# A change to a kernel

A Trainium2 kernel in raw Bass. Each change is traced through the code before it is run; then its result is given, and at the end why.

## The inputs

From the reference program:

~~~python
D_MODEL = 1024
BATCH = 1
SEQ = 256
DEPTH = 1
A_HEADS = 4
A_DK = 128
A_DV = 128
A_W = A_HEADS * A_DK
A_CONV = 4
A_CHUNK = 64
B_CH = 512
B_KERNEL = 31
C_QHEADS = 8
C_KVHEADS = 2
C_HD = 64
C_QW = C_QHEADS * C_HD
C_KW = C_KVHEADS * C_HD
C_WINDOW = 128
REL_BUCKETS = 32
REL_MAX_DIST = 128
N_BRANCH = 3
N_EXPERTS = 32
TOP_K = 4
D_EXPERT = 1024
SWIGLU_LIMIT = 7.0
SWIGLU_ALPHA = 1.702
LN_EPS = 1e-5
RMS_EPS = 1e-6
DEEPNORM_ALPHA = (2 * DEPTH) ** 0.25
DEEPNORM_BETA = (8 * DEPTH) ** -0.25
IN_SPLITS = (A_W, A_W, A_W, A_W, A_HEADS, A_HEADS, 2 * B_CH, C_QW, C_KW, C_KW, N_BRANCH * D_MODEL)
N_IN = sum(IN_SPLITS)
kernel_name = "hybrid_deltanet_conformer_swa_moe"
F32 = jnp.float32
_drawn_inputs = setup_inputs
def setup_inputs(seed: int = 0) -> dict:
    key = jax.random.key(seed)
    ks = jax.random.split(key, 32)
    L, D, E, F = DEPTH, D_MODEL, N_EXPERTS, D_EXPERT
    nrm = lambda i, shape, scale: jax.random.normal(ks[i], shape, F32) * scale
    a_log = jnp.log(jax.random.uniform(ks[5], (L, A_HEADS), F32, 1.0, 16.0))
    dt = jnp.exp(jax.random.uniform(ks[6], (L, A_HEADS), F32, math.log(1e-3), math.log(1e-1)))
    a_dt_bias = dt + jnp.log(-jnp.expm1(-dt))
    return {
        "x": nrm(0, (BATCH, SEQ, D), 1.0),
        "ln_in_g": 1.0 + nrm(1, (D,), 0.02),
        "ln_in_b": nrm(2, (D,), 0.02),
        "rel_bias": nrm(3, (REL_BUCKETS, C_QHEADS), 0.5),
        "w_in": nrm(4, (L, D, N_IN), D ** -0.5),
        "a_conv_w": nrm(7, (L, A_CONV, 3 * A_W), A_CONV ** -0.5),
        "a_log": a_log,
        "a_dt_bias": a_dt_bias,
        "a_norm_g": 1.0 + nrm(8, (L, A_DV), 0.02),
        "w_a_out": nrm(9, (L, A_W, D), A_W ** -0.5 * DEEPNORM_BETA),
        "b_dw_w": nrm(10, (L, B_KERNEL, B_CH), B_KERNEL ** -0.5),
        "b_dw_b": nrm(11, (L, B_CH), 0.02),
        "b_ln_g": 1.0 + nrm(12, (L, B_CH), 0.02),
        "b_ln_b": nrm(13, (L, B_CH), 0.02),
        "w_b_out": nrm(14, (L, B_CH, D), B_CH ** -0.5 * DEEPNORM_BETA),
        "c_sinks": nrm(15, (L, C_QHEADS), 1.0),
        "w_c_out": nrm(16, (L, C_QW, D), C_QW ** -0.5 * DEEPNORM_BETA),
        "w_out": nrm(17, (L, D, D), D ** -0.5 * DEEPNORM_BETA),
        "ln1_g": 1.0 + nrm(18, (L, D), 0.02),
        "ln1_b": nrm(19, (L, D), 0.02),
        "w_router": nrm(20, (L, D, E), D ** -0.5),
        "b_router": nrm(21, (L, E), 0.01),
        "w1": nrm(22, (L, E, D, 2 * F), D ** -0.5),
        "b1": nrm(23, (L, E, 2 * F), 0.02),
        "w2": nrm(24, (L, E, F, D), F ** -0.5 * DEEPNORM_BETA),
        "b2": nrm(25, (L, E, D), 0.02),
        "ln2_g": 1.0 + nrm(26, (L, D), 0.02),
        "ln2_b": nrm(27, (L, D), 0.02),
    }
def setup_inputs(seed=0):
    import zlib
    import numpy as np
    out = dict(_drawn_inputs(seed))
    spreads = {}
    factors = {'rel_bias': 2.75,
     'a_log': 5.309,
     'a_norm_g': 21.361,
     'b_dw_b': 3.35,
     'b_ln_g': 18.666,
     'b_ln_b': 20.588,
     'c_sinks': 8.0,
     'b_router': 6.251,
     'b1': 8.0,
     'b2': 6.452,
     'ln2_g': 7.861,
     'ln2_b': 8.728}
    for name, (base, spread) in spreads.items():
        noise = np.random.default_rng([zlib.crc32(name.encode()), seed]).standard_normal(out[name].shape)
        drawn = base * np.exp(spread * noise) if base else spread * noise
        out[name] = __import__('jax').numpy.asarray(drawn.astype(out[name].dtype))
    for name, factor in factors.items():
        out[name] = (out[name] * factor).astype(out[name].dtype)
    return out
~~~

## The kernel

This version passes the check below. Parts that the changes do not touch are left out, as marked.

~~~python
import math
import numpy as np
import concourse.bass as bass
from concourse import mybir
from contextlib import ExitStack
P = 128
D = 1024
S = 256
DC = D // P
ST = S // P
AH = 4
CH = 64
NB = 4
KB = 31
KA = 4
NE = 32
F = 1024
W1C = 4
NARROW, WIDE = 64, 128
ALPHA = 2.0 ** 0.25
LEVELS = 6
QH, HD = 8, 64
O_AQ, O_AK, O_AV, O_AZ, O_AB, O_BV, O_BG, O_CQ, O_CK, O_G = 0, 512, 1024, 1536, 2048, 2056, 2568, 3080, 3592, 3848
N_IN = 6920
C_ID, C_TRI, C_SUF, C_STR, C_LVL = 0, 128, 256, 384, 512
C_TRI128 = C_LVL + LEVELS * P
C_ONES = C_TRI128 + P
C_IOTA1 = C_ONES + P
C_IOTA0 = C_IOTA1 + P
C_OH = C_IOTA0 + NE
C_I512 = C_OH + 384
C_I128 = C_I512 + P
N_C = C_I128 + P
H_ACW = 0
H_BW = H_ACW + 12 * KA
H_BB = H_BW + NB * KB
H_BG = H_BB + NB
H_BN = H_BG + NB
H_AN = H_BN + NB
N_H = H_AN + 1
R_ALOG, R_DT, R_SINK, R_BR = 0, 4, 8, 16
N_R = R_BR + NE
# ... lines 43 to 66 left out
    seen = (dist >= 0) & (dist < P)
# ... lines 68 to 71 left out
def mixer_jobs():
    jobs = [f"hT{t}{h}" for t in range(ST) for h in range(2)]
    jobs += ["relvec"]
    jobs += ["projBV0", "projBV1", "projBG0", "projBG1", "ab", "CK", "CV"]
    jobs += ["gcol", "grow0", "grow1", "brow0", "brow1"]
    jobs += ["projK0", "projK1", "projQ0", "projQ1", "ssK0", "ssK1", "projV0", "projV1", "projZ0", "ssQ0", "ssQ1"]
    jobs += ["kk0", "kk1", "ktok0", "ktok1", "projZ1", "qk0", "qk1", "vtok0", "vtok1", "projC0", "trT0", "trT1", "projC1"]
    fill = [f"projG{g}{h}" for g in range(6) for h in range(2)]
    attn = []
    for n in range(6):
        attn += [[f"sc{n}"], [f"pt{n}"], [f"pv{n}"]]
    attn = [attn[0], attn[3]] + [x for n in range(6) for x in ([attn[3 * n + 1]] + ([attn[3 * n + 6]] if n < 4 else []) + [attn[3 * n + 2]])]
    for l in range(1, LEVELS):
        jobs += [f"lp{l}0", f"lp{l}1"] + (fill[:1] if l == 3 else [])
        fill = fill[1:] if l == 3 else fill
        if l < LEVELS - 1:
            jobs += [f"lt{l}0", f"lt{l}1"]
        jobs += [f"lu{l}0", f"lu{l}1"] + fill[:1]
        fill = fill[1:]
    jobs += ["wT0", "wT1"]
    k = 0
    for n in range(4):
        jobs += [f"vn{n}"] + fill[:1]
        for x in attn[k:k + 2]:
            jobs += x
        k += 2
        if n == 1:
            jobs += ["bmean"]
        if n == 2:
            jobs += ["bvar"]
        jobs += [f"oT{n}"]
        if n < 3:
            jobs += [f"dS{n}"] + fill[1:2]
        fill = fill[2:]
        for x in attn[k:k + 2]:
            jobs += x
        k += 2
    rest = attn[k:]
    for x, y in zip(rest, ["yB0", "yB1", "yB2", "yB3"] + [None] * len(rest)):
        jobs += x + ([y] if y else [])
    jobs += [y for y in ("yB0", "yB1", "yB2", "yB3") if y not in jobs]
    assert not fill
    jobs += ["rms0", "rms1"]
    jobs += ["yC0", "yC1", "yC2", "yC3", "yA0", "yA1", "yA2", "yA3"]
    jobs += ["mix00", "mix01", "mix10", "mix11"]
    for t in range(ST):
        jobs += [f"h1T{t}0", f"h1T{t}1", f"router{t}"]
    jobs += ["rank", "count", "combT"]
    return jobs
JOBS = mixer_jobs()
BANK = {name: n % 8 for n, name in enumerate(JOBS)}
FILL = {name: n // 8 + 1 for n, name in enumerate(JOBS)}
TILES = ["BV", "BG", "M", "K", "Q", "V", "Z", "C", "G0", "G1", "G2", "G3", "G4", "G5", "WB", "WC", "WA", "WO0", "WO1"]
TILE = {name: n for n, name in enumerate(TILES)}
LAST_JOB = {"BV": "projBV1", "BG": "projBG1", "M": "CV", "K": "projK1", "Q": "projQ1", "V": "projV1", "Z": "projZ1",
            "C": "projC1", "WB": "yB3", "WC": "yC3", "WA": "yA3", "WO0": "mix10", "WO1": "mix11"}
LAST_JOB.update({f"G{g}": f"projG{g}1" for g in range(6)})
NT = len(TILES)
def build(nc, x, lnp, rel, w_in, wa, wb, wc, wo, chan, rows, w_router, w1, b1, w2, b2, cst, out):
    f32, i32, u32 = mybir.dt.float32, mybir.dt.int32, mybir.dt.uint32
    ALU, ACT, AX = mybir.AluOpType, mybir.ActivationFunctionType, mybir.AxisListType
    ctx = ExitStack()
    with ctx:
        def sb(name, shape, dt=f32):
            return ctx.enter_context(nc.sbuf_tensor(name, shape, dt))
        def sem(name):
            return ctx.enter_context(nc.semaphore(name))
        w1s = sb("w1s", [P, W1C, 4096])
        w2s = sb("w2s", [P, 2, 4096])
        consts = sb("consts", [P, N_C])
        chp = sb("chp", [P, N_H])
        rowp = sb("rowp", [P, N_R])
        lngb = sb("lngb", [P, 2, D])
        h = sb("h", [P, ST, D])
        gh = sb("gh", [P, 32, S])
        gates = gh[:, 0:24, :]
        hT = gh[:, 24:32, :]
        w2x = gh[:, :, :].rearrange("p a b -> p (a b)").rearrange("p (q c) -> p q c", q=2)
        arena = sb("arena", [P, 13, 1024])
# ... lines 151 to 154 left out
        def a4(k, n=4):
            return arena[:, k, :].rearrange("p (n c) -> p n c", n=n)
        def w2v(k, n=4):
            return w2s[:, k // 4, (k % 4) * 1024:(k % 4 + 1) * 1024].rearrange("p (n c) -> p n c", n=n)
# ... lines 159 to 177 left out
        bias = w2s[:, 1, 0:2048].rearrange("p (h k) -> p h k", h=8)
        ssc = w2s[:, 1, 2048:3072].rearrange("p (n k) -> p n k", n=2)
        pts = w2s[:, 1, 3072:4096].rearrange("p (n k) -> p n k", n=2)
        wT = at
        oaT = tm
        ocT = kT
        vn = arena[:, 2, 0:512].rearrange("p (n c) -> p n c", n=AH)
# ... lines 185 to 207 left out
        def col(a, b):
            return small[:, a:b]
# ... lines 210 to 232 left out
        rel_d = nc.dram_tensor("relative_vector", (8, P, 384), f32)
        rel_toep = bass.AP(rel_d.ap().tensor, 127, [[383, P], [P * 384, 8], [1, 256]])
        bk = [ctx.enter_context(nc.psum_tensor(f"bank{b}", [P, 512], f32))[:, :] for b in range(8)]
# ... lines 236 to 239 left out
        x_in = [sem(f"x_in{t}") for t in range(ST)]
        params_in, wr_in = sem("params_in"), sem("wr_in")
        ln_in = [sem(f"ln_in{k}") for k in range(3)]
        tile_in = [sem(f"tile_in{k}") for k in range(W1C)]
        w2_in = [[sem(f"w2_in{par}{q}") for q in range(2)] for par in range(2)]
        rel_out, rel_in, store = sem("rel_out"), sem("rel_in"), sem("stored")
        dve_step, act_step, pool_step = sem("dve_step"), sem("act_step"), sem("pool_step")
        names = ("pad_zero relvec_sb ln_used var_ready sd_ready h_ready hT_ready bvin bgate bglu conv_in conv_out silu_done "
                 "sq_ready l2_sd l2_ready beta_ready aa_ready expu g_ready ealog_rd gcs_ready egc_ready eg_ready "
                 "brow_ready dmin dexp dt_ready at_ready qk_ready kb_ready vb_ready mst_ready t_ready u_ready p1_ready "
                 "qd_ready z_ready cq_ready ck_ready cv_ready gates_ready bconv bcent bsq bsd bnorm bsilu wT_ready vn_ready oT_ready st_ready "
# ... lines 251 to 254 left out
        sm = {n: sem(n) for n in names}
        def wait_fill(eng, job):
            eng.wait_ge(filled[BANK[job]], FILL[job])
        block = ctx.enter_context(nc.Block())
        @block.sync
        def _(sp):
            for t in range(ST):
                sp.dma_start(h[:, t, :], x[t * P:(t + 1) * P, :]).then_inc(x_in[t], 16)
            def load_ln(k):
                sp.dma_start(lngb[:, :, :], bass.AP(lnp.tensor, 2 * D * k, [[0, P], [D, 2], [1, D]])).then_inc(ln_in[k], 16)
            load_ln(0)
            sp.dma_start(consts[:, :], cst).then_inc(params_in, 16)
            sp.dma_start(chp[:, :], chan).then_inc(params_in, 16)
            sp.dma_start(rowp[:, :], bass.AP(rows.tensor, 0, [[0, P], [1, N_R]])).then_inc(params_in, 16)
            sp.dma_start(relw[0:32, :], rel).then_inc(params_in, 16)
            def load_tile(name):
                n = TILE[name]
                if n >= W1C:
                    wait_fill(sp, LAST_JOB[TILES[n - W1C]])
                s = n % W1C
                v8 = w1s[:, s, :].rearrange("p (k c) -> p k c", k=DC)
                v4 = w1s[:, s, :].rearrange("p (k c) -> p k c", k=4)
                def cols(a, b):
                    return w_in[:, a:b].rearrange("(k p) c -> p k c", p=P)
                if name == "M":
                    sp.dma_start(v8[:, :, 0:8], cols(O_AB, O_AB + 8)).then_inc(tile_in[s], 16)
                    sp.dma_start(v8[:, :, 128:384], cols(O_CK, O_CK + 256)).then_inc(tile_in[s], 16)
                elif name in ("WA", "WB"):
                    src = wa if name == "WA" else wb
                    sp.dma_start(v4, src.rearrange("(k p) c -> p k c", p=P)).then_inc(tile_in[s], 16)
                elif name == "WC":
                    for g in range(2):
                        sp.dma_start(v4[64 * g:64 * g + 64, :, :],
                                     wc[256 * g:256 * g + 256, :].rearrange("(j c) n -> c j n", c=64)).then_inc(tile_in[s], 16)
                elif name in ("WO0", "WO1"):
                    c = 512 * int(name[2])
                    sp.dma_start(v8, wo[:, c:c + 512].rearrange("(k p) c -> p k c", p=P)).then_inc(tile_in[s], 16)
                elif name == "C":
                    dst = w1s[:, s, :].rearrange("p (k j g c) -> p k g j c", k=DC, j=4, g=2)
                    for k in range(DC):
                        for g in range(2):
                            sp.dma_start(dst[:, k, g], w_in[k * P:(k + 1) * P, O_CQ + 256 * g:O_CQ + 256 * g + 256]
                                         .rearrange("p (j c) -> p j c", j=4)).then_inc(tile_in[s], 16)
                else:
                    base = {"BV": O_BV, "BG": O_BG, "K": O_AK, "Q": O_AQ, "V": O_AV, "Z": O_AZ}.get(name)
                    if base is None:
                        base = O_G + 512 * int(name[1])
                    sp.dma_start(v8, cols(base, base + 512)).then_inc(tile_in[s], 16)
            for n, name in enumerate(TILES):
                load_tile(name)
                if n == 4:
                    sp.wait_ge(sm["relvec_sb"], 1)
                    sp.dma_start(rel_d[:, :, :], relv.rearrange("h (o c) -> h o c", o=1).broadcast_to([8, P, 384])).then_inc(rel_out, 16)
                    sp.wait_ge(rel_out, 16)
                    sp.dma_start(bias, rel_toep).then_inc(rel_in, 16)
            def load_w1(e, j):
                s = (NT + j) % W1C
                src = w1[e, 256 * j:256 * j + 256, :] if isinstance(e, int) else \
                    w1[bass.ds(e, 1), 256 * j:256 * j + 256, :].rearrange("o d c -> (o d) c")
                sp.dma_start(w1s[:, s, :].rearrange("p (k c) -> p k c", k=2), src.rearrange("(k p) c -> p k c", p=P)).then_inc(tile_in[s], 16)
            def load_w2(e, par, q):
                dst = (w2s, w2x)[par][:, q, :].rearrange("p (k c) -> p k c", k=4)
                src = w2[e, 512 * q:512 * q + 512, :] if isinstance(e, int) else \
                    w2[bass.ds(e, 1), 512 * q:512 * q + 512, :].rearrange("o d c -> (o d) c")
                sp.dma_start(dst, src.rearrange("(k p) c -> p k c", p=P)).then_inc(w2_in[par][q], 16)
            sp.wait_ge(sm["mixer_done"], 2)
            load_ln(1)
# ... lines 322 to 324 left out
            for j in range(W1C):
                wait_fill(sp, LAST_JOB[TILES[NT - W1C + j]])
                load_w1(0, j)
            load_w2(0, 0, 0)
            load_w2(0, 0, 1)
            sp.wait_ge(sm["ln_used"], 2)
            load_ln(2)
            sp.wait_ge(sm["mask_ready"], 1)
# ... lines 333 to 335 left out
            def window_before(e):
                return sp.value_load(tab_i[0:1, bass.ds(e + 2 * NE, 1)], min_val=0, max_val=2 * NE)
            def load_first(e):
                last = window_before(e)
                for j in range(W1C):
                    sp.wait_ge(sm["w1_used"], last * 4 + (j + 1))
                    load_w1(e, j)
# ... lines 343 to 352 left out
            for t in range(ST):
                sp.wait_ge(sm["h_ready"], 2 * ST + t + 1)
                sp.dma_start(out[t * P:(t + 1) * P, :], h[:, t, :]).then_inc(store, 16)
            sp.wait_ge(store, 16 * ST)
        @block.gpsimd
        def _(pool):
            pool.wait_ge(params_in, 64)
            pool.wait_ge(sm["at_ready"], 2)
            wait_fill(pool, "vtok1")
            for l in range(1, LEVELS):
                if l > 1:
                    wait_fill(pool, f"lp{l - 1}1")
                m = consts[:, C_LVL + l * P:C_LVL + (l + 1) * P].rearrange("p (o c) -> p o c", o=1).broadcast_to([P, 8, P])
                pool.tensor_tensor(mst, at, m, ALU.mult).then_inc(sm["mst_ready"], 1)
        @block.scalar
        def _(act):
            def drain(job, ins):
                ins.then_inc(drained[BANK[job]], 1)
            def bank(job):
                wait_fill(act, job)
                return bk[BANK[job]]
            n_act = [0]
            def link(ins):
                n_act[0] += 1
                ins.then_inc(act_step, 1)
                act.wait_ge(act_step, n_act[0])
            A = nc.scalar.activation
            act.wait_ge(sm["pad_zero"], 1)
            for t in range(ST):
                act.wait_ge(sm["var_ready"], t + 1)
                A(rstd[:, t:t + 1], mv[:, t, 1:2], ACT.Sqrt, bias=eps5).then_inc(sm["sd_ready"], 1)
            for t in range(ST):
                for hh in range(2):
                    j = f"hT{t}{hh}"
                    link(A(hT[:, 4 * hh:4 * hh + 4, t * P:(t + 1) * P], bank(j).rearrange("p (k c) -> p k c", k=4), ACT.Copy))
                    act.sem_inc(drained[BANK[j]], 1)
                    act.sem_inc(sm["hT_ready"], 1)
            j = "relvec"
            link(A(relv, bank(j)[0:8, 0:384], ACT.Copy))
            act.sem_inc(drained[BANK[j]], 1)
            act.sem_inc(sm["relvec_sb"], 1)
            def proj(job, dst, func=ACT.Copy):
                drain(job, A(dst, bank(job).rearrange("p (n c) -> p n c", n=2), func))
            proj("projBV0", bv[:, 0:2, KB - 1:])
            proj("projBV1", bv[:, 2:4, KB - 1:])
            proj("projBG0", bacc[:, 0:2, :], ACT.Sigmoid)
            j = "projBG1"
            link(A(bacc[:, 2:4, :], bank(j).rearrange("p (n c) -> p n c", n=2), ACT.Sigmoid))
            act.sem_inc(drained[BANK[j]], 1)
            act.sem_inc(sm["bgate"], 1)
            j = "ab"
# ... lines 404 to 429 left out
            def conv_in(x_):
                for hh in range(2):
                    j = f"proj{x_}{hh}"
                    link(A(convin[:, base[x_] + 2 * hh:base[x_] + 2 * hh + 2, KA - 1:], bank(j).rearrange("p (n c) -> p n c", n=2), ACT.Copy))
                    act.sem_inc(drained[BANK[j]], 1)
                act.sem_inc(sm["conv_in"], 1)
            def silu(x_, n):
                act.wait_ge(sm["conv_out"], n)
                link(A(dstT[x_], dstT[x_], ACT.Silu))
                act.sem_inc(sm["silu_done"], 1)
            def l2(x_, n):
                if n > 1:
                    wait_fill(act, "ssK1")
                link(A(sq, dstT[x_], ACT.Square))
                act.sem_inc(sm["sq_ready"], 1)
            def l2_root(x_):
                for hh in range(2):
                    j = f"ss{x_}{hh}"
                    link(A(sq[:, 2 * hh:2 * hh + 2, :], bank(j).rearrange("p (n c) -> p n c", n=2), ACT.Sqrt, bias=eps6))
                    act.sem_inc(drained[BANK[j]], 1)
                act.sem_inc(sm["l2_sd"], 1)
# ... lines 451 to 458 left out
            l2("Q", 2)
            l2_root("Q")
            def gate_z(hh):
                drain(f"projZ{hh}", A(az[:, 2 * hh:2 * hh + 2, :], bank(f"projZ{hh}").rearrange("p (n c) -> p n c", n=2), ACT.Silu))
            gate_z(0)
            silu("V", 3)
            gate_z(1)
            for hh in range(2):
                j = f"projC{hh}"
                link(A(cq[:, 2 * hh:2 * hh + 2, :], bank(j).rearrange("p (n c) -> p n c", n=2), ACT.Copy))
                act.sem_inc(drained[BANK[j]], 1)
            act.sem_inc(sm["cq_ready"], 1)
            def gate(job):
                k = 4 * int(job[5]) + 2 * int(job[6])
                drain(job, A(gates[:, k:k + 2, :], bank(job).rearrange("p (n c) -> p n c", n=2), ACT.Sigmoid))
            def level_p(job):
                t = int(job[3])
                link(A(p1[:, 4 * t:4 * t + 4, :], bank(job).rearrange("p (n c) -> p n c", n=4), ACT.Copy))
                act.sem_inc(drained[BANK[job]], 1)
                act.sem_inc(sm["p1_ready"], 1)
            def w_t(job):
                t = int(job[2])
                link(A(wT[:, 4 * t:4 * t + 4, :], bank(job).rearrange("p (n c) -> p n c", n=4), ACT.Copy, scale=-1.0))
                act.sem_inc(drained[BANK[job]], 1)
                act.sem_inc(sm["wT_ready"], 1)
            def v_new(job):
                r = 64 * (int(job[2]) % 2)
                link(A(vn[r:r + 64, :, :], bank(job)[r:r + 64, :].rearrange("p (n c) -> p n c", n=4), ACT.Copy))
                act.sem_inc(drained[BANK[job]], 1)
                act.sem_inc(sm["vn_ready"], 1)
            def o_t(job):
                n = int(job[2])
                link(A(oaT.rearrange("p a b -> p (a b)").rearrange("p (n c) -> p n c", n=4)[:, :, n * CH:(n + 1) * CH],
                       bank(job)[:, 0:256].rearrange("p (n c) -> p n c", n=4), ACT.Copy))
                act.sem_inc(drained[BANK[job]], 1)
                act.sem_inc(sm["oT_ready"], 1)
            def softmax(n):
                heads, keys = (4, 128) if n < 2 else (2, 256)
                act.wait_ge(sm["ssc_ready"], n + 1)
                for k in range(heads):
                    hd = 4 * n + k if n < 2 else 2 * (n - 2) + k
                    A(ssc[:, n % 2, k * keys:(k + 1) * keys], ssc[:, n % 2, k * keys:(k + 1) * keys], ACT.Exp,
                      bias=mxx[:, n, k:k + 1], accum_out=smx[:, n, k:k + 1])
                    ins = A(esk[:, n, k:k + 1], rowp[:, R_SINK + hd:R_SINK + hd + 1], ACT.Exp, bias=mxx[:, n, k:k + 1])
                ins.then_inc(sm["pexp"], 1)
            def p_t(job):
                n = int(job[2])
                link(A(pts[:, n % 2, :], bank(job), ACT.Copy))
                act.sem_inc(drained[BANK[job]], 1)
                act.sem_inc(sm["pt_ready"], 1)
            def p_v(job):
                n = int(job[2])
                g, j0, nh, q0 = (n, 0, 4, 0) if n < 2 else ((n - 2) // 2, 2 * (n % 2), 2, P)
                r = 64 * g
                link(A(ocT[r:r + 64, j0:j0 + nh, q0:q0 + P], bank(job)[r:r + 64, 0:nh * P].rearrange("p (n c) -> p n c", n=nh), ACT.Copy))
                act.sem_inc(drained[BANK[job]], 1)
                act.sem_inc(sm["oc_ready"], 1)
            def b_var(job):
                drain(job, A(tmpb, bank(job)[:, 0:256], ACT.Sqrt, bias=eps5))
                act.wait_ge(drained[BANK[job]], FILL[job])
                act.sem_inc(sm["bsd"], 1)
                act.wait_ge(sm["bnorm"], 1)
                for c in range(NB):
                    ins = A(bacc[:, c, :], bacc[:, c, :], ACT.Silu, bias=chp[:, H_BN + c:H_BN + c + 1], scale=chp[:, H_BG + c:H_BG + c + 1])
                ins.then_inc(sm["bsilu"], 1)
            def b_square(job):
                act.wait_ge(sm["bcent"], 1)
                A(bv[:, :, 0:S], bacc, ACT.Square).then_inc(sm["bsq"], 1)
# ... lines 527 to 592 left out
        def _(dve):
            V = nc.vector
            n_dve = [0]
            def link(ins):
                n_dve[0] += 1
                ins.then_inc(dve_step, 1)
                dve.wait_ge(dve_step, n_dve[0])
            def signal(ins, *sems):
                link(ins)
                for s in sems:
                    dve.sem_inc(s, 1)
            def bank(job):
                wait_fill(dve, job)
                return bk[BANK[job]]
            def layer_norm(k, t):
                for q in range(2):
                    V.bn_stats(stats[:, t, q, :], h[:, t, 512 * q:512 * q + 512]).then_inc(dve_step, 1)
                    n_dve[0] += 1
                dve.wait_ge(dve_step, n_dve[0])
                V.bn_aggr(mv[:, t, :], stats[:, t, :, :].rearrange("p a b -> p (a b)")).then_inc(sm["var_ready"], 1)
                dve.wait_ge(ln_in[k], 16)
                dve.wait_ge(sm["sd_ready"], ST * k + t + 1)
                link(V.reciprocal(rstd[:, t:t + 1], rstd[:, t:t + 1]))
                link(V.tensor_scalar(h[:, t, :], h[:, t, :], mv[:, t, 0:1], rstd[:, t:t + 1], ALU.subtract, ALU.mult))
                link(V.tensor_tensor(h[:, t, :], h[:, t, :], lngb[:, 0, :], ALU.mult))
                signal(V.tensor_tensor(h[:, t, :], h[:, t, :], lngb[:, 1, :], ALU.add), sm["h_ready"])
                if t == ST - 1:
                    dve.sem_inc(sm["ln_used"], 1)
# ... lines 621 to 625 left out
            for t in range(ST):
                dve.wait_ge(x_in[t], 16)
                layer_norm(0, t)
            signal(V.memset(bv[:, :, 0:KB - 1], 0.0))
            dve.wait_ge(params_in, 64)
            dve.wait_ge(sm["bgate"], 1)
            link(V.tensor_tensor(bv[:, :, KB - 1:], bv[:, :, KB - 1:], bacc, ALU.mult))
            dve.wait_ge(sm["beta_ready"], 1)
# ... lines 634 to 679 left out
                dve.sem_inc(sm["conv_out"], 1)
            def l2(dstT, n, scale):
                dve.wait_ge(sm["l2_sd"], n)
                link(V.reciprocal(sq, sq))
                signal(V.scalar_tensor_tensor(dstT, dstT, scale, sq, ALU.mult, ALU.mult), sm["l2_ready"])
# ... lines 685 to 696 left out
                signal(V.tensor_tensor(at[:, 4 * t:4 * t + 4, :], at[:, 4 * t:4 * t + 4, :], dt_[:, 4 * t:4 * t + 4, :], ALU.mult), sm["at_ready"])
# ... lines 698 to 724 left out
            def conv_b(count):
                for k, c in taps[done[0]:done[0] + count]:
                    w = chp[:, H_BW + c * KB + k:H_BW + c * KB + k + 1]
                    if k == 0:
                        V.tensor_scalar(bacc[:, c, :], bv[:, c, 0:S], w, chp[:, H_BB + c:H_BB + c + 1], ALU.mult, ALU.add).then_inc(sem_conv, 1)
                    else:
                        dve.wait_ge(sem_conv, done[0] - 3)
                        V.scalar_tensor_tensor(bacc[:, c, :], bv[:, c, k:k + S], w, bacc[:, c, :], ALU.mult, ALU.add).then_inc(sem_conv, 1)
                    done[0] += 1
            def level(job, buf, ready):
                t = int(job[3])
                v = buf[:, 4 * t:4 * t + 4, :]
                signal(V.tensor_tensor(v, v, bank(job).rearrange("p (n c) -> p n c", n=4), ALU.subtract), drained[BANK[job]], sm[ready])
# ... lines 738 to 756 left out
            def state(n):
                job = f"dS{n}"
                t, r = n // 2, n % 2
                if n == 0:
                    signal(V.tensor_copy(st, bank(job).rearrange("p (n c) -> p n c", n=4)), drained[BANK[job]], sm["st_ready"])
                    return
                for hh in range(AH):
                    ins = V.scalar_tensor_tensor(st[:, hh, :], st[:, hh, :], eg[:, 4 * t + hh, 64 * r + 63:64 * r + 64],
                                                 bank(job)[:, hh * P:(hh + 1) * P], ALU.mult, ALU.add)
                signal(ins, drained[BANK[job]], sm["st_ready"])
            def merge(br, b, q):
                job = f"y{br}{q}"
                g_ = gates[:, 8 * b + 2 * q:8 * b + 2 * q + 2, :]
                b_ = bank(job).rearrange("p (n c) -> p n c", n=2)
                dst = mxT[:, 2 * q:2 * q + 2, :]
                if br == "B":
                    signal(V.tensor_tensor(dst, b_, g_, ALU.mult), drained[BANK[job]])
                else:
                    signal(V.tensor_tensor(g_, b_, g_, ALU.mult), drained[BANK[job]])
                    signal(V.tensor_tensor(dst, dst, g_, ALU.add), *([sm["mx_ready"]] if br == "A" else []))
# ... lines 777 to 792 left out
                    dve.sem_inc(sm["conv_out"], 1)
# ... lines 794 to 899 left out
        def _(pe):
            mm = nc.tensor.matmul
            def tr(o, i):
                return nc.tensor.transpose(o, i, ident)
            def open_bank(job):
                if FILL[job] > 1:
                    pe.wait_ge(drained[BANK[job]], FILL[job] - 1)
                return bk[BANK[job]]
            def close(job, ins):
                ins.then_inc(filled[BANK[job]], 1)
            seen = {}
            def tile(name):
                n = TILE[name]
                s = n % W1C
                if name not in seen:
                    parts = {"M": 2, "WC": 2, "C": 16}
                    total = sum(parts.get(TILES[m], 1) for m in range(s, n + 1, W1C))
                    pe.wait_ge(tile_in[s], 16 * total)
                    seen[name] = True
                return w1s[:, s, :]
            tile_total = [sum({"M": 2, "WC": 2, "C": 16}.get(TILES[m], 1) for m in range(s, NT, W1C)) for s in range(W1C)]
            def proj(job, name, cols):
                w = tile(name).rearrange("p (k c) -> p k c", k=DC)
                b = open_bank(job)
                for n, c in enumerate(cols):
                    for k in range(DC):
                        ins = mm(b[:, n * S:(n + 1) * S], lhsT=w[:, k, c:c + P], rhs=hT[:, k, :], start=k == 0, stop=k == DC - 1)
                close(job, ins)
            srcT = {"K": kT, "Q": qT}
            level_n = {}
            for job in JOBS:
                if job[:2] == "hT" or job[:3] == "h1T":
                    t, hh = int(job[-2]), int(job[-1])
                    pe.wait_ge(params_in, 64)
                    pe.wait_ge(sm["h_ready"], t + 1 + (ST if job[1] == "1" else 0))
                    b = open_bank(job)
                    for k in range(4):
                        ins = tr(b[:, k * P:(k + 1) * P], h[:, t, (4 * hh + k) * P:(4 * hh + k + 1) * P])
                    close(job, ins)
                elif job == "relvec":
                    pe.wait_ge(sm["pad_zero"], 1)
                    close(job, mm(open_bank(job)[0:8, 0:384], lhsT=relw[:, :], rhs=consts[0:33, C_OH:C_OH + 384], start=True, stop=True))
                    pe.wait_ge(sm["hT_ready"], 4)
                elif job[:4] == "proj":
                    x_ = job[4:-1]
                    name = {"BV": "BV", "BG": "BG", "K": "K", "Q": "Q", "V": "V", "Z": "Z", "C": "C"}.get(x_, x_)
                    c0 = 256 * int(job[-1])
                    proj(job, name, (c0, c0 + P))
                elif job == "ab":
                    w = tile("M").rearrange("p (k c) -> p k c", k=DC)
                    b = open_bank(job)
                    for t in range(ST):
                        for k in range(DC):
                            ins = mm(b[:, 8 * t:8 * t + 8], lhsT=hT[:, k, t * P:(t + 1) * P], rhs=w[:, k, 0:8], start=k == 0, stop=k == DC - 1)
                    close(job, ins)
                elif job == "CK":
                    proj(job, "M", (P,))
                elif job == "CV":
                    w = tile("M").rearrange("p (k c) -> p k c", k=DC)
                    b = open_bank(job)
                    for t in range(ST):
                        for k in range(DC):
                            ins = mm(b[:, P * t:P * t + P], lhsT=hT[:, k, t * P:(t + 1) * P], rhs=w[:, k, 2 * P:3 * P], start=k == 0, stop=k == DC - 1)
                    close(job, ins)
                elif job == "gcol":
                    pe.wait_ge(sm["g_ready"], 1)
# ... lines 966 to 990 left out
                elif job[1:4] == "tok":
                    t = int(job[4])
                    if job[0] == "v":
                        pe.wait_ge(sm["silu_done"], 3)
                    b = open_bank(job)
                    for hh in range(AH):
# ... lines 997 to 1162 left out
            def scatter(last=False):
                for t in range(ST):
                    for k in range(2):
                        ins = mm(acc[t][k][:, :], lhsT=ptw[:, t, :], rhs=ys[:, 512 * k:512 * k + 512], start=False, stop=last, skip_group_check=True)
                return ins
            def turn_weights(g, bank_):
                for t in range(ST):
                    ins = tr(bank_[:, t * P:(t + 1) * P], pw[:, t, :])
                ins.then_inc(sm["pt_filled"], 1)
# ... lines 1172 to 1246 left out
def kernel(**inputs):
# ... lines 1248 to 1267 left out
    args = [nc.dram_tensor(k, v.shape, _mybir.dt.from_np(v.dtype), kind="ExternalInput").ap() for k, v in arrays.items()]
    args.append(nc.dram_tensor("out_dram", (S, D), _mybir.dt.float32, kind="ExternalOutput").ap())
# ... lines 1270 to 1273 left out
~~~

## The check

Each version is built for the chip and then run in the instruction-level simulator with its race detector on. The run must end, and the outputs must be finite and agree with the reference within bounds. A version can fail by a data race, a semaphore race, a deadlock, NaN or inf, wrong values, a read of memory that it has not written, or a refusal by the build. The simulator fills memory that was never written with NaN and refuses most reads of bytes that still belong to an earlier tile.

## Change 1, to the kernel above

~~~diff
--- before.py
+++ after.py
@@ -121,11 +121,12 @@
 JOBS = mixer_jobs()
 BANK = {name: n % 8 for n, name in enumerate(JOBS)}
 FILL = {name: n // 8 + 1 for n, name in enumerate(JOBS)}
-TILES = ["BV", "BG", "M", "K", "Q", "V", "Z", "C", "G0", "G1", "G2", "G3", "G4", "G5", "WB", "WC", "WA", "WO0", "WO1"]
+PROJ = [name for name in JOBS if name.startswith("proj")]
+RAW, SPLIT = 3, 2
+PARTS = {"projC0": 4, "projC1": 4}
+TILES = ["WB", "WC", "WA", "WO0", "WO1"]
 TILE = {name: n for n, name in enumerate(TILES)}
-LAST_JOB = {"BV": "projBV1", "BG": "projBG1", "M": "CV", "K": "projK1", "Q": "projQ1", "V": "projV1", "Z": "projZ1",
-            "C": "projC1", "WB": "yB3", "WC": "yC3", "WA": "yA3", "WO0": "mix10", "WO1": "mix11"}
-LAST_JOB.update({f"G{g}": f"projG{g}1" for g in range(6)})
+LAST_JOB = {"WB": "yB3", "WC": "yC3", "WA": "yA3", "WO0": "mix10", "WO1": "mix11"}
 NT = len(TILES)
 def build(nc, x, lnp, rel, w_in, wa, wb, wc, wo, chan, rows, w_router, w1, b1, w2, b2, cst, out):
     f32, i32, u32 = mybir.dt.float32, mybir.dt.int32, mybir.dt.uint32
@@ -136,6 +137,12 @@
             return ctx.enter_context(nc.sbuf_tensor(name, shape, dt))
         def sem(name):
             return ctx.enter_context(nc.semaphore(name))
+        f32r = mybir.dt.float32r
+        with nc.sbuf_tensor("raw_w", [P, RAW, 2048], f32) as raw_w, \
+                nc.sbuf_tensor("hT_lo", [P, DC, S], f32r) as hT_lo, \
+                nc.sbuf_tensor("w_hi", [P, SPLIT, DC, 256], f32r) as w_hi, \
+                nc.sbuf_tensor("w_lo", [P, SPLIT, DC, 256], f32r) as w_lo:
+            pass
         w1s = sb("w1s", [P, W1C, 4096])
         w2s = sb("w2s", [P, 2, 4096])
         consts = sb("consts", [P, N_C])
@@ -143,6 +150,8 @@
         rowp = sb("rowp", [P, N_R])
         lngb = sb("lngb", [P, 2, D])
         h = sb("h", [P, ST, D])
+        with nc.sbuf_tensor("below_hT", [P, 24, S], f32), nc.sbuf_tensor("hT_hi", [P, DC, S], f32r) as hT_hi:
+            pass
         gh = sb("gh", [P, 32, S])
         gates = gh[:, 0:24, :]
         hT = gh[:, 24:32, :]
@@ -178,6 +187,8 @@
         bias = w2s[:, 1, 0:2048].rearrange("p (h k) -> p h k", h=8)
         ssc = w2s[:, 1, 2048:3072].rearrange("p (n k) -> p n k", n=2)
         pts = w2s[:, 1, 3072:4096].rearrange("p (n k) -> p n k", n=2)
+        hT0 = arena[:, 11:13, :].rearrange("p a b -> p (a b)").rearrange("p (k c) -> p k c", k=DC)
+        wM = arena[:, 7:11, :].rearrange("p a b -> p (a b)").rearrange("p (k c) -> p k c", k=DC)
         wT = at
         oaT = tm
         ocT = kT
@@ -240,11 +251,13 @@
         x_in = [sem(f"x_in{t}") for t in range(ST)]
         params_in, wr_in = sem("params_in"), sem("wr_in")
         ln_in = [sem(f"ln_in{k}") for k in range(3)]
+        raw_in = [sem(f"raw_in{k}") for k in range(RAW)]
+        m_in = sem("m_tile_in")
         tile_in = [sem(f"tile_in{k}") for k in range(W1C)]
         w2_in = [[sem(f"w2_in{par}{q}") for q in range(2)] for par in range(2)]
         rel_out, rel_in, store = sem("rel_out"), sem("rel_in"), sem("stored")
         dve_step, act_step, pool_step = sem("dve_step"), sem("act_step"), sem("pool_step")
-        names = ("pad_zero relvec_sb ln_used var_ready sd_ready h_ready hT_ready bvin bgate bglu conv_in conv_out silu_done "
+        names = ("hT0_ready hT_split hi_ready lo_ready pad_zero relvec_sb ln_used var_ready sd_ready h_ready hT_ready bvin bgate bglu conv_in conv_out silu_done "
                  "sq_ready l2_sd l2_ready beta_ready aa_ready expu g_ready ealog_rd gcs_ready egc_ready eg_ready "
                  "brow_ready dmin dexp dt_ready at_ready qk_ready kb_ready vb_ready mst_ready t_ready u_ready p1_ready "
                  "qd_ready z_ready cq_ready ck_ready cv_ready gates_ready bconv bcent bsq bsd bnorm bsilu wT_ready vn_ready oT_ready st_ready "
@@ -267,46 +280,57 @@
             sp.dma_start(chp[:, :], chan).then_inc(params_in, 16)
             sp.dma_start(rowp[:, :], bass.AP(rows.tensor, 0, [[0, P], [1, N_R]])).then_inc(params_in, 16)
             sp.dma_start(relw[0:32, :], rel).then_inc(params_in, 16)
+            def cols(a, b):
+                return w_in[:, a:b].rearrange("(k p) c -> p k c", p=P)
+            def load_half(n):
+                name = PROJ[n][4:-1]
+                if n >= RAW:
+                    sp.wait_ge(sm["lo_ready"], n - RAW + 1)
+                dst = raw_w[:, n % RAW, :].rearrange("p (k c) -> p k c", k=DC)
+                hh = int(PROJ[n][-1])
+                if name == "C":
+                    for j in range(2):
+                        for g in range(2):
+                            a = O_CQ + 256 * g + 64 * (2 * hh + j)
+                            sp.dma_start(dst[:, :, 128 * j + 64 * g:128 * j + 64 * g + 64], cols(a, a + 64)).then_inc(raw_in[n % RAW], 16)
+                else:
+                    base = {"BV": O_BV, "BG": O_BG, "K": O_AK, "Q": O_AQ, "V": O_AV, "Z": O_AZ}.get(name)
+                    if base is None:
+                        base = O_G + 512 * int(name[1])
+                    sp.dma_start(dst, cols(base + 256 * hh, base + 256 * hh + 256)).then_inc(raw_in[n % RAW], 16)
             def load_tile(name):
                 n = TILE[name]
-                if n >= W1C:
+                if name == "WB":
+                    sp.wait_ge(sm["lo_ready"], len(PROJ))
+                elif n < W1C:
+                    wait_fill(sp, PROJ[-1])
+                else:
                     wait_fill(sp, LAST_JOB[TILES[n - W1C]])
                 s = n % W1C
                 v8 = w1s[:, s, :].rearrange("p (k c) -> p k c", k=DC)
                 v4 = w1s[:, s, :].rearrange("p (k c) -> p k c", k=4)
-                def cols(a, b):
-                    return w_in[:, a:b].rearrange("(k p) c -> p k c", p=P)
-                if name == "M":
-                    sp.dma_start(v8[:, :, 0:8], cols(O_AB, O_AB + 8)).then_inc(tile_in[s], 16)
-                    sp.dma_start(v8[:, :, 128:384], cols(O_CK, O_CK + 256)).then_inc(tile_in[s], 16)
-                elif name in ("WA", "WB"):
+                if name in ("WA", "WB"):
                     src = wa if name == "WA" else wb
                     sp.dma_start(v4, src.rearrange("(k p) c -> p k c", p=P)).then_inc(tile_in[s], 16)
                 elif name == "WC":
                     for g in range(2):
                         sp.dma_start(v4[64 * g:64 * g + 64, :, :],
                                      wc[256 * g:256 * g + 256, :].rearrange("(j c) n -> c j n", c=64)).then_inc(tile_in[s], 16)
-                elif name in ("WO0", "WO1"):
+                else:
                     c = 512 * int(name[2])
                     sp.dma_start(v8, wo[:, c:c + 512].rearrange("(k p) c -> p k c", p=P)).then_inc(tile_in[s], 16)
-                elif name == "C":
-                    dst = w1s[:, s, :].rearrange("p (k j g c) -> p k g j c", k=DC, j=4, g=2)
-                    for k in range(DC):
-                        for g in range(2):
-                            sp.dma_start(dst[:, k, g], w_in[k * P:(k + 1) * P, O_CQ + 256 * g:O_CQ + 256 * g + 256]
-                                         .rearrange("p (j c) -> p j c", j=4)).then_inc(tile_in[s], 16)
-                else:
-                    base = {"BV": O_BV, "BG": O_BG, "K": O_AK, "Q": O_AQ, "V": O_AV, "Z": O_AZ}.get(name)
-                    if base is None:
-                        base = O_G + 512 * int(name[1])
-                    sp.dma_start(v8, cols(base, base + 512)).then_inc(tile_in[s], 16)
-            for n, name in enumerate(TILES):
-                load_tile(name)
-                if n == 4:
+            for n in range(len(PROJ)):
+                load_half(n)
+                if n == 2:
+                    sp.dma_start(wM[:, :, 0:8], cols(O_AB, O_AB + 8)).then_inc(m_in, 16)
+                    sp.dma_start(wM[:, :, 128:384], cols(O_CK, O_CK + 256)).then_inc(m_in, 16)
+                if n == 6:
                     sp.wait_ge(sm["relvec_sb"], 1)
                     sp.dma_start(rel_d[:, :, :], relv.rearrange("h (o c) -> h o c", o=1).broadcast_to([8, P, 384])).then_inc(rel_out, 16)
                     sp.wait_ge(rel_out, 16)
                     sp.dma_start(bias, rel_toep).then_inc(rel_in, 16)
+            for name in TILES:
+                load_tile(name)
             def load_w1(e, j):
                 s = (NT + j) % W1C
                 src = w1[e, 256 * j:256 * j + 256, :] if isinstance(e, int) else \
@@ -356,14 +380,28 @@
             sp.wait_ge(store, 16 * ST)
         @block.gpsimd
         def _(pool):
-            pool.wait_ge(params_in, 64)
-            pool.wait_ge(sm["at_ready"], 2)
-            wait_fill(pool, "vtok1")
-            for l in range(1, LEVELS):
+            def low(n):
+                pool.wait_ge(sm["hi_ready"], n + 1)
+                pool.tensor_tensor(w_lo[:, n % SPLIT, :, :], raw_w[:, n % RAW, :].rearrange("p (k c) -> p k c", k=DC),
+                                   w_hi[:, n % SPLIT, :, :], ALU.subtract).then_inc(sm["lo_ready"], 1)
+            def level(l):
                 if l > 1:
                     wait_fill(pool, f"lp{l - 1}1")
+                else:
+                    pool.wait_ge(params_in, 64)
+                    pool.wait_ge(sm["at_ready"], 2)
+                    wait_fill(pool, "vtok1")
                 m = consts[:, C_LVL + l * P:C_LVL + (l + 1) * P].rearrange("p (o c) -> p o c", o=1).broadcast_to([P, 8, P])
                 pool.tensor_tensor(mst, at, m, ALU.mult).then_inc(sm["mst_ready"], 1)
+            for n in range(SPLIT):
+                low(n)
+            for job in JOBS:
+                if job == "projC1":
+                    level(1)
+                if job in PROJ[:-SPLIT]:
+                    low(PROJ.index(job) + SPLIT)
+                if job[:2] == "lp" and job[3] == "1" and int(job[2]) + 1 < LEVELS:
+                    level(int(job[2]) + 1)
         @block.scalar
         def _(act):
             def drain(job, ins):
@@ -372,6 +410,16 @@
                 wait_fill(act, job)
                 return bk[BANK[job]]
             n_act = [0]
+            def high(n):
+                loads = sum(PARTS.get(PROJ[m], 1) for m in range(n % RAW, n + 1, RAW))
+                act.wait_ge(raw_in[n % RAW], 16 * loads)
+                if n >= SPLIT:
+                    wait_fill(act, PROJ[n - SPLIT])
+                nc.scalar.activation(w_hi[:, n % SPLIT, :, :], raw_w[:, n % RAW, :].rearrange("p (k c) -> p k c", k=DC),
+                                     ACT.Copy).then_inc(sm["hi_ready"], 1)
+            def next_high(job):
+                if PROJ.index(job) + SPLIT < len(PROJ):
+                    high(PROJ.index(job) + SPLIT)
             def link(ins):
                 n_act[0] += 1
                 ins.then_inc(act_step, 1)
@@ -381,22 +429,32 @@
             for t in range(ST):
                 act.wait_ge(sm["var_ready"], t + 1)
                 A(rstd[:, t:t + 1], mv[:, t, 1:2], ACT.Sqrt, bias=eps5).then_inc(sm["sd_ready"], 1)
+            high(0)
             for t in range(ST):
                 for hh in range(2):
                     j = f"hT{t}{hh}"
-                    link(A(hT[:, 4 * hh:4 * hh + 4, t * P:(t + 1) * P], bank(j).rearrange("p (k c) -> p k c", k=4), ACT.Copy))
+                    b_ = bank(j).rearrange("p (k c) -> p k c", k=4)
+                    A(hT_hi[:, 4 * hh:4 * hh + 4, t * P:(t + 1) * P], b_, ACT.Copy).then_inc(sm["hT_ready"], 1)
+                    if t == ST - 1 and hh == 0:
+                        high(1)
+            for t in range(ST):
+                for hh in range(2):
+                    j = f"hT{t}{hh}"
+                    link(A(hT0[:, 4 * hh:4 * hh + 4, t * P:(t + 1) * P], bank(j).rearrange("p (k c) -> p k c", k=4), ACT.Copy))
                     act.sem_inc(drained[BANK[j]], 1)
-                    act.sem_inc(sm["hT_ready"], 1)
+            act.sem_inc(sm["hT0_ready"], 1)
             j = "relvec"
             link(A(relv, bank(j)[0:8, 0:384], ACT.Copy))
             act.sem_inc(drained[BANK[j]], 1)
             act.sem_inc(sm["relvec_sb"], 1)
             def proj(job, dst, func=ACT.Copy):
+                next_high(job)
                 drain(job, A(dst, bank(job).rearrange("p (n c) -> p n c", n=2), func))
             proj("projBV0", bv[:, 0:2, KB - 1:])
             proj("projBV1", bv[:, 2:4, KB - 1:])
             proj("projBG0", bacc[:, 0:2, :], ACT.Sigmoid)
             j = "projBG1"
+            next_high(j)
             link(A(bacc[:, 2:4, :], bank(j).rearrange("p (n c) -> p n c", n=2), ACT.Sigmoid))
             act.sem_inc(drained[BANK[j]], 1)
             act.sem_inc(sm["bgate"], 1)
@@ -430,6 +488,7 @@
             def conv_in(x_):
                 for hh in range(2):
                     j = f"proj{x_}{hh}"
+                    next_high(j)
                     link(A(convin[:, base[x_] + 2 * hh:base[x_] + 2 * hh + 2, KA - 1:], bank(j).rearrange("p (n c) -> p n c", n=2), ACT.Copy))
                     act.sem_inc(drained[BANK[j]], 1)
                 act.sem_inc(sm["conv_in"], 1)
@@ -459,16 +518,19 @@
             l2("Q", 2)
             l2_root("Q")
             def gate_z(hh):
+                next_high(f"projZ{hh}")
                 drain(f"projZ{hh}", A(az[:, 2 * hh:2 * hh + 2, :], bank(f"projZ{hh}").rearrange("p (n c) -> p n c", n=2), ACT.Silu))
             gate_z(0)
             silu("V", 3)
             gate_z(1)
             for hh in range(2):
                 j = f"projC{hh}"
+                next_high(j)
                 link(A(cq[:, 2 * hh:2 * hh + 2, :], bank(j).rearrange("p (n c) -> p n c", n=2), ACT.Copy))
                 act.sem_inc(drained[BANK[j]], 1)
             act.sem_inc(sm["cq_ready"], 1)
             def gate(job):
+                next_high(job)
                 k = 4 * int(job[5]) + 2 * int(job[6])
                 drain(job, A(gates[:, k:k + 2, :], bank(job).rearrange("p (n c) -> p n c", n=2), ACT.Sigmoid))
             def level_p(job):
@@ -626,6 +688,11 @@
             for t in range(ST):
                 dve.wait_ge(x_in[t], 16)
                 layer_norm(0, t)
+            for t in range(ST):
+                for hh in range(2):
+                    dve.wait_ge(sm["hT_ready"], 2 * t + hh + 1)
+                    V.tensor_tensor(hT_lo[:, 4 * hh:4 * hh + 4, t * P:(t + 1) * P], bank(f"hT{t}{hh}").rearrange("p (k c) -> p k c", k=4),
+                                    hT_hi[:, 4 * hh:4 * hh + 4, t * P:(t + 1) * P], ALU.subtract).then_inc(sm["hT_split"], 1)
             signal(V.memset(bv[:, :, 0:KB - 1], 0.0))
             dve.wait_ge(params_in, 64)
             dve.wait_ge(sm["bgate"], 1)
@@ -907,23 +974,25 @@
                 return bk[BANK[job]]
             def close(job, ins):
                 ins.then_inc(filled[BANK[job]], 1)
-            seen = {}
             def tile(name):
-                n = TILE[name]
-                s = n % W1C
-                if name not in seen:
-                    parts = {"M": 2, "WC": 2, "C": 16}
-                    total = sum(parts.get(TILES[m], 1) for m in range(s, n + 1, W1C))
-                    pe.wait_ge(tile_in[s], 16 * total)
-                    seen[name] = True
+                s = TILE[name] % W1C
+                pe.wait_ge(tile_in[s], 16 * sum(2 if m == "WC" else 1 for m in TILES[s:TILE[name] + 1:W1C]))
                 return w1s[:, s, :]
-            tile_total = [sum({"M": 2, "WC": 2, "C": 16}.get(TILES[m], 1) for m in range(s, NT, W1C)) for s in range(W1C)]
-            def proj(job, name, cols):
-                w = tile(name).rearrange("p (k c) -> p k c", k=DC)
+            tile_total = [sum(2 if m == "WC" else 1 for m in TILES[s::W1C]) for s in range(W1C)]
+            def proj(job):
+                n = PROJ.index(job)
+                pe.wait_ge(sm["lo_ready"], n + 1)
+                if n == 0:
+                    pe.wait_ge(sm["hT_split"], 4)
                 b = open_bank(job)
-                for n, c in enumerate(cols):
+                hi, lo = w_hi[:, n % SPLIT, :, :], w_lo[:, n % SPLIT, :, :]
+                hi, lo = (v.rearrange("p k (j c) -> p k j c", j=2) for v in (hi, lo))
+                for j in range(2):
                     for k in range(DC):
-                        ins = mm(b[:, n * S:(n + 1) * S], lhsT=w[:, k, c:c + P], rhs=hT[:, k, :], start=k == 0, stop=k == DC - 1)
+                        o = b[:, j * S:(j + 1) * S]
+                        mm(o, lhsT=hi[:, k, j], rhs=hT_hi[:, k, :], start=k == 0, stop=False)
+                        mm(o, lhsT=hi[:, k, j], rhs=hT_lo[:, k, :], start=False, stop=False)
+                        ins = mm(o, lhsT=lo[:, k, j], rhs=hT_hi[:, k, :], start=False, stop=k == DC - 1)
                 close(job, ins)
             srcT = {"K": kT, "Q": qT}
             level_n = {}
@@ -939,27 +1008,26 @@
                 elif job == "relvec":
                     pe.wait_ge(sm["pad_zero"], 1)
                     close(job, mm(open_bank(job)[0:8, 0:384], lhsT=relw[:, :], rhs=consts[0:33, C_OH:C_OH + 384], start=True, stop=True))
-                    pe.wait_ge(sm["hT_ready"], 4)
                 elif job[:4] == "proj":
-                    x_ = job[4:-1]
-                    name = {"BV": "BV", "BG": "BG", "K": "K", "Q": "Q", "V": "V", "Z": "Z", "C": "C"}.get(x_, x_)
-                    c0 = 256 * int(job[-1])
-                    proj(job, name, (c0, c0 + P))
+                    proj(job)
                 elif job == "ab":
-                    w = tile("M").rearrange("p (k c) -> p k c", k=DC)
+                    pe.wait_ge(m_in, 32)
+                    pe.wait_ge(sm["hT0_ready"], 1)
                     b = open_bank(job)
                     for t in range(ST):
                         for k in range(DC):
-                            ins = mm(b[:, 8 * t:8 * t + 8], lhsT=hT[:, k, t * P:(t + 1) * P], rhs=w[:, k, 0:8], start=k == 0, stop=k == DC - 1)
+                            ins = mm(b[:, 8 * t:8 * t + 8], lhsT=hT0[:, k, t * P:(t + 1) * P], rhs=wM[:, k, 0:8], start=k == 0, stop=k == DC - 1)
                     close(job, ins)
                 elif job == "CK":
-                    proj(job, "M", (P,))
+                    b = open_bank(job)
+                    for k in range(DC):
+                        ins = mm(b[:, 0:S], lhsT=wM[:, k, P:2 * P], rhs=hT0[:, k, :], start=k == 0, stop=k == DC - 1)
+                    close(job, ins)
                 elif job == "CV":
-                    w = tile("M").rearrange("p (k c) -> p k c", k=DC)
                     b = open_bank(job)
                     for t in range(ST):
                         for k in range(DC):
-                            ins = mm(b[:, P * t:P * t + P], lhsT=hT[:, k, t * P:(t + 1) * P], rhs=w[:, k, 2 * P:3 * P], start=k == 0, stop=k == DC - 1)
+                            ins = mm(b[:, P * t:P * t + P], lhsT=hT0[:, k, t * P:(t + 1) * P], rhs=wM[:, k, 2 * P:3 * P], start=k == 0, stop=k == DC - 1)
                     close(job, ins)
                 elif job == "gcol":
                     pe.wait_ge(sm["g_ready"], 1)
~~~

### Trace

1. Hunks in order.
- `PROJ` (28 jobs), `RAW, SPLIT = 3, 2`, `PARTS`; `TILES` shrinks to five, `NT = 5`.
- `raw_w`, `hT_lo`, `w_hi`, `w_lo` are allocated and released before `w1s`; `below_hT`, `hT_hi` likewise before `gh`.
- `hT0 = arena[:, 11:13]`, `wM = arena[:, 7:11]`.
- Semaphores `raw_in[3]`, `m_in`, `hT0_ready`, `hT_split`, `hi_ready`, `lo_ready`.
- SP: `load_half`, new waits in `load_tile`, `wM` loads at n == 2, relative vector at n == 6.
- Pool: `low(n)` interleaved with `level(l)`.
- ACT: `high`, `next_high`, `hT_hi` copies, `hT0` copies.
- DVE: `hT_lo = bank - hT_hi`.
- PE: `tile`, three-matmul `proj`, `ab`/`CK`/`CV` on `wM` and `hT0`; the wait `hT_ready >= 4` is removed.

2. Aliases. Per partition `raw_w` is 24 KiB, `hT_lo` 8 KiB, `w_hi` 16 KiB, `w_lo` 16 KiB: 64 KiB, the size of `w1s` (4 × 16 KiB). If the released bytes are reused in order, slot 0 is `raw_w[0:2]`, slot 1 is `raw_w[2]` and `hT_lo`, slot 2 is `w_hi`, slot 3 is `w_lo`. `WB` (slot 0) waits `lo_ready >= 28`, after the last Pool read of `raw_w`, and each `low` follows its `high`. `WC`, `WA`, `WO0` wait `wait_fill(sp, PROJ[-1])`, which is `projG51`; matmuls complete in program order. `WO1` (slot 0) waits `yB3`. `hT_hi` covers `gh[:, 24:32]`. No growth in space, and these overwrites are ordered. The slots of `load_w1` use `(NT + j) % W1C` = 1,2,3,0 with waits on `WC`, `WA`, `WO0`, `WO1`, whose slots are 1,2,3,0: consistent.

3. Order of `PROJ`: BV0, BV1, BG0, BG1, K0, K1, Q0, Q1, V0, V1, Z0, Z1, C0 (12), C1 (13), then G00..G51 (14..27). `raw_in` counts: `high(12)` uses slot 0 with m = 0,3,6,9,12, loads 1+1+1+1+4 = 8, wait 128; `high(13)` slot 1, m = 1,4,7,10,13, also 8. Only one load group per slot is in flight, since `load_half(n)` waits `lo_ready >= n - 2`. `high(n)` overwrites `w_hi[n % 2]` after `wait_fill(act, PROJ[n - 2])`; that job waited `lo_ready >= n - 1`, so `low(n - 2)` has read it. `low(n)` waits `hi_ready >= n + 1`, hence also follows job n - 2's reads of `w_lo`. The ring holds.

4. Deadlock around Pool. Pool's order: low0..low14 (low14 at `projC0`), `level(1)`, low15 at `projC1`, `level(2)` at `lp11`, low16 at G00. `level(1)` needs `vtok1` filled and `at_ready >= 2`; `vtok1` precedes `projC0` on PE and follows `projZ1` (needs low11). `high(14)` needs `projC0` filled, which needs low12, issued earlier. `lp10` needs `level(1)`, behind low14, behind `high(14)`: available. G00 needs low14, G01 needs low15, G10 needs low16 after `level(3)`, which waits `lp21`, earlier on PE than G10. SP at n == 6 waits `relvec_sb`, which ACT raises before any `next_high`. `load_half(6)` needs low3, from `high(3)` at `projBV1`. No cycle among printed lines; the ACT dispatch loop for gates is left out.

5. Banks of the `hT` jobs. `hT00`, `hT01`, `hT10`, `hT11` are jobs 0..3, banks 0..3, fill 1. Each bank now has three readers over all 128 partitions:
- ACT `A(hT_hi[...], b_, ACT.Copy).then_inc(sm["hT_ready"], 1)`;
- DVE `V.tensor_tensor(hT_lo[...], bank(f"hT{t}{hh}")..., hT_hi[...], ALU.subtract).then_inc(sm["hT_split"], 1)` after `dve.wait_ge(sm["hT_ready"], 2 * t + hh + 1)`;
- ACT again, `link(A(hT0[...], bank(j)..., ACT.Copy))`.
The first and second are ordered by `hT_ready`. Is the third ordered against the second? `bank(j)` on ACT waits only on `filled`, already met. ACT has no wait on `hT_split` anywhere; only PE has one, in `proj` at n == 0. DVE waits on nothing that the `hT0` copies raise.

6. Running it. ACT issues hi copies of banks 0, 1, 2, `high(1)`, bank 3, then `hT0` copies of banks 0, 1, 2, 3. DVE enters its loop only after `layer_norm(0, 1)` ends, that is, when `h_ready` reaches 2. It reads banks 0 and 1 early, bank 2 after `hT_ready >= 3`, bank 3 after `hT_ready >= 4`. In typical timing DVE reads bank 3 while ACT copies bank 0, so the streams probably miss each other in time, but no semaphore relates DVE's read of bank b to ACT's second read of bank b, for any b. The Trainium skill, "PSUM — Partial Sum Buffer", states that any two different engines on one bank and quadrant at once raise a collision, a ScalarE read against a VectorE read included, and that colliding readers get wrong data. This pair is unordered on every schedule: a PSUM bank conflict.

7. Reuse of those banks. ACT raises `drained[0..3]` after the `hT0` copy alone. Next writers: `relvec` is job 4 (bank 4), `projBV0` bank 5, `projBV1` 6, `projBG0` 7, `projBG1` job 8 bank 0, `ab` bank 1, `CK` bank 2, `CV` bank 3. `projBV0` waits `hT_split >= 4` on PE before any of them, so the PE overwrite comes after DVE's reads. This suspicion is closed by `pe.wait_ge(sm["hT_split"], 4)`, which also covers the removed `hT_ready` wait for `hT_hi`.

8. `wM` and `hT0`. `ab` waits `m_in >= 32` and `hT0_ready >= 1`; `CK` and `CV` follow on PE. Columns read from `wM` are 0:8, 128:256, 256:384, all loaded. Which other names occupy `arena[:, 7:13]`, and when they are first written, stands in lines left out, so their order against the `wM` DMAs and the `CV` reads cannot be traced.

9. Operands. `w_hi`, `w_lo`, `hT_hi`, `hT_lo` are float32r, written by ACT, Pool and DVE; both operands of the new matmuls are float32r; the DMAs go into float32 `raw_w`, so no cast on the SP queue. Pool touches SBUF only; DVE has one PSUM input. Whether Pool may write float32r, the Trainium skill does not say. Accumulation: j = 1's `start` clears the bank's bits only after j = 0's group is complete. C layout: column 128j + 64g holds `O_CQ + 256g + 64(2hh + j)`, matching the former `(k j g c)` order. The product omits only lo × lo.

10. Weighing. Ring counts, aliases of `w1s` and bank reuse close. A build refusal over float32r or a clash in the arena is possible but not shown by printed lines. The unordered ACT and DVE reads of banks 0..3 in steps 5 and 6 follow from printed lines, come at the start of the run, and hold on every schedule. The forecast is a PSUM bank conflict reported as a data race; a pass remains possible if the detector lets read against read through.

Verdict before the run: it fails with a data race (chance of passing: 40 in 100).

### Result

The version failed with a data race.

~~~text
PsumBankConflict: PSUM bank conflict (core 0): Activation READ(bank0) and the earlier DVE READ(bank0) both use PSUM bank 0, partitions 0-31, and nothing orders them: the earlier instruction is DVE instruction #20 and engine Activation is only synchronized with DVE instructions through #19.
Prior Instruction I-1234 : DVE TensorTensor wait:S[bank_filled0]>=1 out=[dt.float32r@hT_lo_set:[[2048, 128], [256, 4], [1, 128]]] in=[dt.float32@bank0_set:[[512, 128], [1, 512]], dt.float32r@hT_hi_set:[[2048, 128], [256, 4], [1, 128]]] op=AluOpType.subtract  update:S[hT_split]++1
Current Instruction I-429 : ACT Activation wait:S[bank_filled0]>=1 out=[dt.float32@arena_set+11264:[[13312, 128], [256, 4], [1, 128]]] in=[dt.float32@bank0_set:[[512, 128], [1, 512]], 0, 1, 0] func=ActivationFunctionType.Copy  update:S[act_step]++1
~~~

## Trying a fix

Steps 5 and 6 found it. DVE instruction #20, I-1234, is the `hT_lo` subtraction reading bank 0; I-429 is ACT's `hT0` copy. ACT is synchronized only through DVE #19. The missing wait on `hT_split` concerns banks 0 to 3 alike, so it belongs inside that loop.

~~~diff
--- before.py
+++ after.py
@@ -441,4 +441,5 @@
                 for hh in range(2):
                     j = f"hT{t}{hh}"
+                    act.wait_ge(sm["hT_split"], 2 * t + hh + 1)
                     link(A(hT0[:, 4 * hh:4 * hh + 4, t * P:(t + 1) * P], bank(j).rearrange("p (k c) -> p k c", k=4), ACT.Copy))
                     act.sem_inc(drained[BANK[j]], 1)
~~~

The wait counts 1 to 4 match DVE's four reads in order, so each second ACT read follows the DVE read of its bank, and `drained` then covers both readers. DVE needs only `hT_ready`, raised in ACT's earlier loop, so no cycle arises. The remaining risk is a second fault hidden so far: the owners of `arena[:, 7:13]` stand in left-out lines, and the float32r operands or the released-space aliases may clash. A pass is somewhat more likely than not. Chance of passing: 66 in 100.

The patched version passed the check.

The run confirms that the wait closes the conflict and that nothing else stops the check; the patched version was not run on a chip. It cures the fault with the exact count for each bank, and gives up the freedom of ACT's `hT0` copy of a bank to run before or beside DVE's read of it. The arena and float32r risks in the forecast did not show.

## Why change 1 failed

The rule is the one in step 6, from the Trainium skill, "PSUM — Partial Sum Buffer": two engines may not use one bank and quadrant at once, even when both only read. Before the change, ACT alone read the `hT` fills of these banks among the printed lines, so no such pair existed. The increment of `hT_split` rides on the DVE instruction itself and fires on completion, so the wait cures the fault.

A chip is exposed too: where the reads overlap, that page reports a collision error and wrong data. Whether they overlap on a chip is not run.

The trace in hindsight. Step 5 decided it, with step 6 for the read-against-read rule. Two details of the trace need correcting, and neither touches the fault. `PROJ` holds 26 jobs (14, plus 12 for the gates), not the 28 of step 1, so the wait in step 2 is `lo_ready >= 26` and the gate jobs in step 3 are 14 to 25. Step 4 puts low16 after `level(3)`, but Pool issues low16 at G00, before `level(3)` at `lp21`; the absence of a cycle there is unaffected.

The result settles the doubt in step 10: the detector does not let read against read through. The patched version adds only the wait, so the build accepts the float32r operands of step 9, and the arena doubt of step 8 raises nothing in the simulator; neither is settled for the chip. Steps 4 and 8 rested on left-out lines, step 2 on an assumed reuse order, and step 6's timing remark was a guess, not run. The trace named no second fault.

To carry over. When a change adds a reader of a PSUM bank on another engine, list every read of that bank and find what orders each ScalarE and VectorE pair that shares a 32-partition quadrant of it, by one semaphore or a chain of them, reads against reads included. A wait on the bank being filled orders a reader after the matmul, not after another engine's read of that same fill.
